# A change to a kernel

A Trainium2 kernel in raw Bass. Each change is traced through the code before it is run; then its result is given, and at the end why.

## The inputs

From the reference program:

~~~python
D_MODEL = 1024
BATCH = 1
SEQ = 512
DEPTH = 2
GRID_W = 64
D_MIX = D_MODEL
ATTN_WIDTH = D_MIX // 2
SSD_WIDTH = D_MIX - ATTN_WIDTH
HEAD_DIM = 64
N_Q_HEADS = ATTN_WIDTH // HEAD_DIM
N_KV_HEADS = 2
KV_WIDTH = N_KV_HEADS * HEAD_DIM
Q_BLOCK = 128
ROPE_THETA = 10000.0
ROPE_AXIS_DIM = HEAD_DIM // 2
SSD_HEAD_DIM = 64
SSD_HEADS = SSD_WIDTH // SSD_HEAD_DIM
SSD_GROUPS = 2
D_STATE = 128
D_CONV = 5
CONV_PAD = D_CONV // 2
CHUNK = 128
CONV_CH = SSD_WIDTH + 2 * SSD_GROUPS * D_STATE
DT_MIN = 0.001
DT_MAX = 0.1
D_IN_PROJ = ATTN_WIDTH + 2 * KV_WIDTH + SSD_WIDTH + CONV_CH + 2 * SSD_HEADS
D_FF = -(-8 * D_MODEL // (3 * 256)) * 256
EPS = 1e-6
DEPTH_2 = 1
HG_HEADS = 8
HG_HEAD_DIM = 128
HG_WIDTH = HG_HEADS * HG_HEAD_DIM
HG_CHUNK = 64
LRU_WIDTH = D_MODEL
LRU_HEADS = 8
LRU_HEAD_DIM = LRU_WIDTH // LRU_HEADS
LRU_CONV = 4
LRU_C = 8.0
CONV_WIDTH = D_MODEL
CONV_KERNEL = 31
N_BRANCH = 3
D_FF_2 = 2816
_first_inputs = second_inputs
_narrow_inputs = second_inputs
def setup_inputs(seed=0):
    out = dict(first_inputs(seed))
    for name, value in second_inputs(seed + 1).items():
        if name != "x":
            out[name + "_2"] = value
    return out
def setup_inputs(seed=0):
    import zlib
    import numpy as np
    out = dict(_drawn_inputs(seed))
    spreads = {}
    factors = {'q_norm_w': 8.0,
     'k_norm_w': 8.0,
     'cv_dw_b_2': 3.15,
     'cv_ln_g_2': 5.155,
     'cv_ln_b_2': 5.108}
    for name, (base, spread) in spreads.items():
        noise = np.random.default_rng([zlib.crc32(name.encode()), seed]).standard_normal(out[name].shape)
        drawn = base * np.exp(spread * noise) if base else spread * noise
        out[name] = __import__('jax').numpy.asarray(drawn.astype(out[name].dtype))
    for name, factor in factors.items():
        out[name] = (out[name] * factor).astype(out[name].dtype)
    return out
~~~

## The kernel

This version passes the check below. Parts that the changes do not touch are left out, as marked.

~~~python
import numpy as np
import concourse.bass as bass
from concourse import mybir
F32 = mybir.dt.float32
F32R = mybir.dt.float32r
U8 = mybir.dt.uint8
ALU = mybir.AluOpType
ACT = mybir.ActivationFunctionType
AX = mybir.AxisListType.X
P = 128
T = 512
D = 1024
DT = 8
FT = 22
NH = 8
CH = 4
RAW = 4
SPL = 4
LOOK = 3
SLOT = 1024
LEVELS = (64, 32, 16, 8, 4, 2, 1)
TAPS = 31
TINY = 2.0 ** -63
def plan():
    s = []
    def fm(name, i, c0, rows=((0, DT),)):
        for r0, nr in rows:
            s.append((name, i, r0, nr, c0, P))
    def tm(name, i, c0):
        for r0 in range(0, DT, 2):
# ... lines 31 to 43 stand in the diff
            fm("w_gate", l, j * P)
            fm("w_up", l, j * P)
        for j in range(DT):
# ... lines 47 to 92 left out
    def copy(self, *a, **k):
        return lambda e: e.copy(*a, **k)
    def activation(self, *a, **k):
        return lambda e: e.activation(*a, **k)
    def tensor_tensor(self, *a, **k):
        return lambda e: e.tensor_tensor(*a, **k)
    def tensor_scalar(self, *a, **k):
        return lambda e: e.tensor_scalar(*a, **k)
    def scalar_tensor_tensor(self, *a, **k):
        return lambda e: e.scalar_tensor_tensor(*a, **k)
# ... lines 103 to 106 left out
    def tensor_copy(self, *a, **k):
        return lambda e: e.tensor_copy(*a, **k)
# ... lines 109 to 116 left out
    def transpose(self, *a, **k):
        return lambda e: e.transpose(*a, **k)
class Engine:
    def __init__(self, sem):
        self.sem, self.n, self.queue, self.seen = sem, 0, [], {}
    def wait(self, *tokens):
        for sem, value in tokens:
            if self.seen.get(id(sem), 0) < value:
                self.seen[id(sem)] = value
                self.queue.append(lambda e, s=sem, v=value: e.wait_ge(s, v))
    def op(self, make):
        self.n += 1
        instruction = make(Record())
        self.queue.append(lambda e: instruction(e).then_inc(self.sem, 1))
        return (self.sem, self.n)
    def quiet(self, make):
        self.queue.append(make(Record()))
    def now(self):
        return (self.sem, self.n)
def build(nc, xkeep, stream, xin, vecs, consts, masks, rope, hbias, gates, out):
    slots = plan()
# ... lines 138 to 140 left out
    def sb(name, kib, shape, dt=F32):
        return nc.alloc_sbuf_tensor_at(name, [P] + shape, dt, offset=base + int(kib * K))
    X = sb("X", 0, [DT, T])
    WR = sb("WR", 16, [RAW, SLOT])
    WHI = sb("WHI", 32, [SPL, SLOT], F32R)
    WLO = sb("WLO", 48, [SPL, SLOT], F32R)
    CON = sb("CON", 64, [7, P])
    VEC = sb("VEC", 67.5, [nvec])
    MSK = sb("MSK", 71, [8, P], U8)
    MSF = sb("MSF", 74, [8, P])
# ... lines 151 to 155 left out
    QNS = sb("QNS", 72.5, [2])
    SQ = sb("SQ", 74, [2, T])
    HF = sb("HF", 78, [2, T])
    RS = sb("RS", 82, [T])
    HHI = sb("HHI", 84, [DT, T], F32R)
    HLO = sb("HLO", 100, [DT, T], F32R)
    YHI = sb("YHI", 116, [DT, T], F32R)
# ... lines 163 to 169 stand in the diff
    Z = sb("Z", 156, [CH, T])
    XBC = sb("XBC", 164, [DT, T])
# ... lines 172 to 177 left out
    RSM = sb("RSM", 206.0625, [4])
    RIN = sb("RIN", 206.125, [4])
# ... lines 180 to 206 stand in the diff
    GB = sb("GB", 12, [2, T])
    YL = sb("YL", 0, [DT, T])
# ... lines 209 to 211 left out
    CB = sb("CB", 156, [T])
# ... lines 213 to 215 left out
    CU = sb("CU", 164, [DT, T])
    VH = sb("VH", 180, [CH, D])
    MG = sb("MG", 180, [DT, T])
    QT = sb("QT", 196, [2, T])
    KT = sb("KT", 200, [2, T])
# ... lines 221 to 228 left out
    GM = sb("GM", 196, [T])
    GW = sb("GW", 198, [2, 256])
    LMU = sb("LMU", 196, [T])
    PS = [nc.alloc_psum_tensor(f"PS{i}", [P, 512], F32) for i in range(8)]
    IDN, ONES, BONES, TRIF, TRIB, UP, LOW = (CON[:, i, :] for i in range(7))
    def vec(name, i=0, n=1):
        return VEC[:, at[name] + i:at[name] + i + n]
    sems = {}
    def sem(name):
        sems[name] = nc.alloc_semaphore(name)
        return sems[name]
    pe, dve, act, pool = (Engine(sem(n)) for n in ("s_pe", "s_dve", "s_act", "s_pool"))
    sp = Engine(None)
    engines = (pe, dve, act, pool)
# ... lines 243 to 248 stand in the diff
        (g or sp).queue.append(lambda e: e.dma_start(dst, src).then_inc(s, 16))
# ... lines 250 to 259 stand in the diff
    act.wait(mask_bytes)
    offset, o = [], 0
    for _, _, _, nr, _, ncol in slots:
        offset.append(o)
        o += P * nr * ncol
    state = {"load": 0, "split": 0, "next": 0}
    raw_free, split_free, split_done = {}, {}, {}
# ... lines 267 to 274 left out
        src = stream[offset[i]:offset[i] + P * n].rearrange("(p n) -> p n", p=P)
        load(WR[:, i % RAW, 0:n], src, s_w[i % RAW], 0)
    def split_slot():
        i = state["split"]
        if i >= len(slots):
            return
        state["split"] += 1
        n = slots[i][3] * slots[i][5]
        raw, hi, lo = WR[:, i % RAW, 0:n], WHI[:, i % SPL, 0:n], WLO[:, i % SPL, 0:n]
        landed = (s_w[i % RAW], 16 * (i // RAW + 1))
        act.wait(landed)
        dve.wait(landed)
        if i >= SPL:
            act.wait(split_free[i - SPL])
            dve.wait(split_free[i - SPL])
        a = act.op(lambda e: e.copy(hi, raw))
        dve.wait(a)
        b = dve.op(lambda e: e.tensor_tensor(lo, raw, hi.bitcast(F32), ALU.subtract))
# ... lines 293 to 341 stand in the diff
        for r0, nr in rows:
            k, hi, lo = take(name, i, r0, c0)
            for r in range(nr):
                pe.wait(*ready[r0 + r])
                first, final = r0 + r == 0, r0 + r == rows[-1][0] + rows[-1][1] - 1
                mm(PS[b][:, :], hi[:, r, :], rhi[:, r0 + r, :], first, False)
                mm(PS[b][:, :], hi[:, r, :], rlo[:, r0 + r, :], False, False)
# ... lines 349 to 357 stand in the diff
        for r0 in range(0, DT, 2):
            k, hi, lo = take(name, i, r0, c0)
            for c in range(CH):
                for r in range(2):
                    pe.wait(*ready[r0 + r])
                    a, l = HHI[:, r0 + r, c * P:(c + 1) * P], HLO[:, r0 + r, c * P:(c + 1) * P]
                    first, final = r0 + r == 0, r0 + r == DT - 1
                    mm(PS[bs[c]][:, :], a, hi[:, r, :], first, False)
# ... lines 366 to 393 stand in the diff
        act.wait(*ready, *free)
        a = act.op(lambda e: e.copy(hi, src))
        dve.wait(a, *ready, *free)
        return a, dve.op(lambda e: e.tensor_tensor(lo, src, hi.bitcast(F32), ALU.subtract))
    def norm_split(w):
        for g in (act, dve):
            g.wait(*everything())
        rs = mean_square()
        ready, free = [], [(), ()]
        for j in range(DT):
            dve.wait(rs, *x_ready[j], *free[j % 2])
# ... lines 405 to 410 left out
    def norm_x(w):
        rs = mean_square()
        for j in range(DT):
            dve.wait(rs, *x_ready[j])
# ... lines 415 to 417 left out
    spills = [0]
    def spill():
        spills[0] += 1
        for r in x_ready:
            pool.wait(*r)
        return load(xkeep, X[:, :, :].rearrange("p a b -> p (a b)"), s_spill, 16 * spills[0], pool)
    def restore(*users):
        pool.wait(*users)
        for j in range(DT):
            x_ready[j] = [load(X[:, j, :], xkeep[:, j * T:(j + 1) * T], s_back[j], 16 * spills[0], pool)]
    def add_to_x(j, b, t, scale=1.0):
        dve.wait(t, *x_ready[j])
# ... lines 430 to 450 stand in the diff
    def rotated(j, raw, copied, w, done):
        dve_last = done[-1:]
        act.wait(copied, *dve_last)
# ... lines 454 to 464 left out
        for dst, plain, turned in ([(Q[:, j, :], None, 0)] if j < 4 else [(KD[:, 0, :], 1, 3), (KD[:, 1, :], 2, 4)]):
# ... lines 466 to 474 left out
            dve.wait(qn, t2, *done[-1:])
# ... lines 476 to 483 left out
    def attention(qk, v_ready, parts):
# ... lines 485 to 519 left out
        def values(half):
            h, q0 = half // 2, 256 * (half % 2)
            lo = 64 * (h % 2)
            b = bank("side")
            pe.wait(pt_done[2 * half], pt_done[2 * half + 1], *v_ready)
            for k in range(CH):
                t = mm(PS[b][lo:lo + 64, 0:256], V[:, k, 64 * (h // 4):64 * (h // 4) + 64], PT[:, half % 2, k, :],
                       k == 0, k == CH - 1, last=k == CH - 1)
            pt_free[half % 2] = (t,)
            a, l = split(YHI[lo:lo + 64, h // 2, q0:q0 + 256], YLO[lo:lo + 64, h // 2, q0:q0 + 256],
                         PS[b][lo:lo + 64, 0:256], (t,))
            freed(b, a, l)
            parts[h // 2] += [a, l]
# ... lines 533 to 543 left out
    def block1(l):
        cols = lambda name, i=0, n=1: VEC[:, at[name, l] + i:at[name, l] + i + n]
        for g in (dve, act, pool, pe, sp):
            g.wait(*everything())
# ... lines 548 to 553 left out
        ready = norm_split(at["nmix", l])
        dve.op(lambda e: e.tensor_scalar(QNS[:, 0:1], cols("qn"), 0.125, None, ALU.mult))
# ... lines 556 to 575 stand in the diff
        def v_out(b, t):
            act.wait(t)
            v_ready.append(act.op(lambda e: e.copy(V[:, :, :].rearrange("p a b -> p (a b)"), PS[b][:, :])))
            freed(b, v_ready[-1])
        def dt_out(b, t):
            dve.wait(t)
            v_ready.append(dve.op(lambda e: e.tensor_tensor(
# ... lines 583 to 643 stand in the diff
            t = g.op(make)
            for o_ in (dve, act):
# ... lines 646 to 659 left out
        step_ = sd(4)
# ... lines 661 to 671 left out
        ex = chain(act, lambda e: e.activation(EX[:, :, :, :].rearrange("p a b c -> p (a b c)"), PS[b][:, 0:320], ACT.Exp), t)
        freed(b, ex)
# ... lines 674 to 700 stand in the diff
            yield
# ... lines 702 to 708 stand in the diff
                xcd[d] = (t,)
                got.append((d, c, b, t))
            yield
            for d, c, b, t in got:
# ... lines 713 to 716 left out
                else:
                    dve.wait(prev[d])
                    s = dve.op(lambda e: e.tensor_tensor(
                        by_head(S[:, n, :]), by_head(S[:, n - 1, :]), heads_by(EX[:, 4, c, 8 * d:8 * d + 8]), ALU.mult))
                    dve.wait(s)
                    s = dve.op(lambda e: e.tensor_tensor(S[:, n, :], S[:, n, :], PS[b][:, :], ALU.add))
# ... lines 723 to 730 stand in the diff
                ts = mm(PS[bs][:, g * P:(g + 1) * P], XBC[:, 4 + g, c * P:(c + 1) * P], XBC[:, 6 + g, c * P:(c + 1) * P],
                        True, True, last=True)
            ras = []
            for d, tri, side_, M, RA, DEC, W, XC in ways:
                dve.wait(*ra_read[d])
# ... lines 736 to 741 left out
            dve.wait(ts, *ws, *w_read)
# ... lines 743 to 750 left out
            for d, tri, side_, M, RA, DEC, W, XC in ways:
# ... lines 752 to 759 left out
                for g, (b, t) in enumerate(bd):
                    act.wait(t, *ws)
# ... lines 762 to 766 left out
            ws = []
            for d, tri, side_, M, RA, DEC, W, XC in ways:
                dve.wait(decays[d], *both)
                for g in range(2):
# ... lines 771 to 777 stand in the diff
            for d in range(2):
                if (d, c) not in st:
# ... lines 780 to 783 left out
                for g in range(2):
                    t = mm(PS[b][:, 256 * g:256 * g + 256], XBC[:, 6 + g, c * P:(c + 1) * P], S[:, n, 256 * g:256 * g + 256],
                           True, True, last=True)
                offs.append((d, b, t))
            yb = bank()
            pe.wait(*ws, *xs_)
# ... lines 790 to 795 left out
            for d, b, t in offs:
                dve.wait(t, y, *sq)
# ... lines 798 to 836 left out
    def gated(dst, b, t, bias, tmp, free=()):
# ... lines 838 to 868 left out
    def recurrence(j, inputs, v_ready, parts, seen):
        f, k, q, g = inputs
        LF, HK, HQ, HGS = (B[:, j % 2, :] for B in (FB, KB, QB, GB))
        last = seen[-1]
        dve.wait(f, k, *last)
# ... lines 874 to 883 left out
        pool.wait(*last)
# ... lines 885 to 889 left out
        for c in range(CH):
            o = slice(c * P, (c + 1) * P)
            cb = dve.op(lambda e: e.tensor_tensor_scan(CB[:, o], ONES, LF[:, o], 0.0, ALU.mult, ALU.add))
        yield
# ... lines 894 to 901 stand in the diff
                nb = T // (2 * h)
                cbv, hd = blk(CB[:, :]), blk(HD[:, i % 2, :])
                if i >= 2:
                    dve.wait(*muls[i - 2])
# ... lines 906 to 910 left out
            n = i - 1
            if 0 <= n < nl:
# ... lines 913 to 926 stand in the diff
                sac = dve.op(lambda e: e.copy_predicated(
# ... lines 928 to 939 stand in the diff
                for c in range(CH):
                    t = mm(PS[b][:, c * P:(c + 1) * P], lhs[:, c * P:(c + 1) * P], rhs[:, c * P:(c + 1) * P], True, True,
                           last=c == CH - 1)
                prods[n] = (b, t)
            yield
        act.wait(*muls[nl - 1], *muls[nl - 2], cb)
# ... lines 946 to 954 left out
        used = (prods[nl - 1][1], prods[nl][1])
        dve.wait(eb, ek, *used)
        pool.wait(ek, *used)
# ... lines 958 to 974 left out
        act.wait(ta, tb, *last)
# ... lines 976 to 994 left out
        sq = act.op(lambda e: e.activation(SQ[:, 0, :], PS[bo][:, :], ACT.Square))
# ... lines 996 to 1009 left out
        parts[j] = split(YHI[:, j, :], YLO[:, j, :], HF[:, 0, :], (y,))
# ... lines 1011 to 1024 left out
        done[j] = act.op(lambda e: e.copy(CU[:, j, :], acc))
        yield
    sga_free = [(), ()]
    mg = {}
# ... lines 1029 to 1043 left out
        mg[j] = (y,)
    def lru(j, x, gw, gw_used, gelu, out_, last):
# ... lines 1046 to 1081 left out
        mu = act.op(lambda e: e.activation(GM[:, :], GM[:, :], ACT.Exp, scale=0.5))
        yield
        dve.wait(mu, u)
# ... lines 1085 to 1089 left out
        out_[j] = dve.op(lambda e: e.tensor_tensor(YL[:, j, :], GG[:, j % 2, :], GR[:, :], ALU.mult))
    def over_channels(src, ready):
        b = bank("side")
        for j in range(DT):
            pe.wait(*ready[j])
            t = mm(PS[b][:, :], ONES, src(j), j == 0, j == DT - 1, last=True)
        return b, t
    def block2():
        ffn(at["nf1"], "ffn1_w_in_2", "ffn1_w_in_2", "ffn1_w_out_2", 0, 2816, 0.5)
        for g in (dve, act, pool, pe, sp):
            g.wait(*everything())
# ... lines 1101 to 1105 left out
        lt = [pool.op(lambda e: e.memset(QT[:, :, :], 0.0))]
        for g in (dve, pe):
            g.wait(*lt)
        pool.wait(*lt)
        ready = norm_split(at["nmix2"])
        v_ready = []
        for g_ in range(2):
            for c, (b, t) in enumerate(product_tokens(m, 0, 2048 + 512 * g_, ready)):
                dve.wait(t, hb)
                v_ready.append(dve.op(lambda e: e.tensor_tensor(
                    VH[:, c, 512 * g_:512 * g_ + 512], PS[b][:, :], HB[:, 512 * g_:512 * g_ + 512], ALU.add)))
# ... lines 1117 to 1122 stand in the diff
                yield from conv_taps(j, cu[j], done)
        filler.append(all_taps())
        for j in range(8):
# ... lines 1126 to 1146 left out
            sq = act.op(lambda e: e.activation(QB[:, p, :], PS[bq][:, :], ACT.Sigmoid, bias=biased(j)))
            act.wait(tg)
# ... lines 1149 to 1151 left out
            dve.wait(sq, tq)
            q = dve.op(lambda e: e.scalar_tensor_tensor(QB[:, p, :], PS[bq][:, :], biased(j), QB[:, p, :], ALU.add, ALU.mult))
            freed(bq, q)
            dve.wait(sg, tg)
            g = dve.op(lambda e: e.scalar_tensor_tensor(GB[:, p, :], PS[bg][:, :], biased(24 + j), GB[:, p, :], ALU.add, ALU.mult))
# ... lines 1157 to 1163 stand in the diff
        gelu, yl, gw_used = {}, {}, [(), ()]
        sp.wait(*everything())
        for j in range(8):
# ... lines 1167 to 1171 left out
                act.wait(yl[j - 2])
            x = act.op(lambda e: e.activation(LX[:, j % 2, :], PS[b][:, :], ACT.Identity, bias=biased(32 + j)))
# ... lines 1174 to 1185 stand in the diff
            b, t = product("w_branch_2", 0, j * P, YHI, YLO, parts)
            merge(j, b, t, s, SGA[:, j % 2, :], True)
# ... lines 1188 to 1252 stand in the diff
        block1(l)
    norm_x(at["fnorm"])
# ... lines 1255 to 1257 left out
    for j in range(DT):
        sp.wait(*x_ready[j])
        load(out[:, j * T:(j + 1) * T], X[:, j, :], s_out, 0)
    sp.wait((s_out, 16 * DT))
# ... lines 1262 to 1276 left out
    masks = [(j // (2 * h) == t // (2 * h)) & (j % (2 * h) < h) & (t % (2 * h) >= h) for h in LEVELS] + [j == t]
    masks = np.stack(masks, 1).astype(np.float32)
# ... lines 1279 to 1285 left out
    turned = np.zeros((P, P), np.float32)
# ... lines 1287 to 1292 left out
    for src in (np.eye(P, dtype=np.float32), turned):
# ... lines 1294 to 1303 left out
    for name, i, r0, nr, c0, ncol in plan():
# ... lines 1305 to 1335 left out
    xin = np.ascontiguousarray(a["x"][0].T.reshape(DT, P, T).transpose(1, 0, 2))
    hbias = np.ascontiguousarray(np.broadcast_to(a["b_in_mix_2"][0, 2048:3072][None, :], (P, D)))
    gates = np.ascontiguousarray(a["lru_gate_w_2"][0].transpose(1, 2, 0, 3).reshape(8, P, 256))
    consts, masks, rope = shape_constants()
# ... lines 1340 to 1346 left out
    xkeep = nc.dram_tensor("xkeep", (P, DT * T), _mybir.dt.float32, kind="Internal").ap()
# ... lines 1348 to 1351 left out
~~~

## The check

Each version is built for the chip and then run in the instruction-level simulator with its race detector on. The run must end, and the outputs must be finite and agree with the reference within bounds. A version can fail by a data race, a semaphore race, a deadlock, NaN or inf, wrong values, a read of memory that it has not written, or a refusal by the build. The simulator fills memory that was never written with NaN and refuses most reads of bytes that still belong to an earlier tile.

## Change 1, to the kernel above

~~~diff
--- before.py
+++ after.py
@@ -31,13 +31,13 @@
             s.append((name, i, r0, 2, c0, 512))
     down = ((0, 8), (8, 8), (16, 6))
     for l in range(2):
+        for j in range(8):
+            fm("w_in", l, 1280 + j * P)
+        tm("w_in", l, 768)
+        fm("w_in", l, 2192)
         for j in (4, 0, 1, 2, 3):
             fm("w_in", l, j * P)
         fm("w_in", l, 640)
-        fm("w_in", l, 2192)
-        tm("w_in", l, 768)
-        for j in range(8):
-            fm("w_in", l, 1280 + j * P)
         for j in range(DT):
             fm("w_out", l, j * P)
         for j in range(FT):
@@ -163,7 +163,7 @@
     YLO = sb("YLO", 132, [DT, T], F32R)
     FHI = sb("FHI", 116, [FT, T], F32R)
     FLO = sb("FLO", 160, [FT, T], F32R)
-    RQ = sb("RQ", 0, [7, T])
+    RQ = sb("RQ", 0, [4, T])
     RT = sb("RT", 148, [5, P])
     COS = sb("COS", 150.5, [T])
     SIN = sb("SIN", 152.5, [T])
@@ -180,27 +180,28 @@
     DTR = sb("DTR", 206.25, [CH, 16])
     SGB = sb("SGB", 74, [4, T])
     RRS = sb("RRS", 82, [T])
-    XST = sb("XST", 84, [CH, T])
-    BT = sb("BT", 92, [CH, 256])
-    STF = sb("STF", 96, [3, T])
-    STB = sb("STB", 102, [3, T])
-    RAF = sb("RAF", 108, [8, P])
-    DEF = sb("DEF", 112, [8, P])
-    RAB = sb("RAB", 0, [8, P])
-    DEB = sb("DEB", 4, [8, P])
-    YB = sb("YB", 8, [T])
-    SD = sb("SD", 10, [7, CH, 16])
-    EX = sb("EX", 12, [5, CH, 16])
-    DTE = sb("DTE", 13.5, [CH, 16])
-    SS = sb("SS", 14, [2, 8])
-    WF = sb("WF", 148, [8, P])
-    WB = sb("WB", 152, [8, P])
-    XCF = sb("XCF", 74, [T])
-    XCB = sb("XCB", 76, [T])
-    XCD = sb("XCD", 78, [T])
-    MF = sb("MF", 80, [2, P])
-    MB = sb("MB", 81, [2, P])
-    YA = sb("YA", 82, [T])
+    XST = XBC
+    BT = sb("BT", 8, [CH, 256])
+    XCD = sb("XCD", 12, [T])
+    XCE = sb("XCE", 14, [T])
+    MF = sb("MF", 12, [2, P])
+    MB = sb("MB", 13, [2, P])
+    STF = sb("STF", 124, [3, T])
+    SD = sb("SD", 130, [7, CH, 16])
+    STB = sb("STB", 140, [3, T])
+    EX = sb("EX", 146, [5, CH, 16])
+    DTE = sb("DTE", 147.25, [CH, 16])
+    SS = sb("SS", 147.5, [2, 8])
+    RAF = sb("RAF", 84, [8, P])
+    DEF = sb("DEF", 88, [8, P])
+    RAB = sb("RAB", 92, [8, P])
+    DEB = sb("DEB", 96, [8, P])
+    WF = sb("WF", 100, [8, P])
+    WB = sb("WB", 104, [8, P])
+    XCF = sb("XCF", 108, [T])
+    XCB = sb("XCB", 110, [T])
+    YA = sb("YA", 112, [T])
+    YB = sb("YB", 114, [T])
     FB = sb("FB", 0, [2, T])
     KB = sb("KB", 4, [2, T])
     QB = sb("QB", 8, [2, T])
@@ -243,6 +244,7 @@
     s_con, s_rope, s_hb, s_out = sem("s_con"), sem("s_rope"), sem("s_hb"), sem("s_out")
     s_spill = sem("s_spill")
     s_back = [sem(f"s_back{i}") for i in range(DT)]
+    s_x = [sem(f"s_x{i}") for i in range(DT)]
     s_gw = [sem(f"s_gw{i}") for i in range(2)]
     s_w = [sem(f"s_w{i}") for i in range(RAW)]
     def load(dst, src, s, value, g=None):
@@ -250,10 +252,10 @@
         return (s, value)
     def everything():
         return [g.now() for g in engines]
-    load(X[:, :, :], xin, s_con, 0)
     load(VEC[:, :], vecs, s_con, 0)
     load(CON[:, :, :], consts, s_con, 0)
-    con = load(MSF[:, :, :], masks, s_con, 64)
+    x_ready = [[load(X[:, j, :], xin[:, j, :], s_x[j], 16, act)] for j in range(DT)]
+    con = load(MSF[:, :, :], masks, s_con, 48)
     for g in engines:
         g.wait(con)
     mask_bytes = dve.op(lambda e: e.tensor_copy(MSK[:, :, :], MSF[:, :, :]))
@@ -293,49 +295,64 @@
         raw_free[i] = (a, b)
         split_done[i] = (a, b)
         load_slot()
+    def advance():
+        while state["split"] < state["next"] + LOOK and (state["split"] < SPL or state["split"] - SPL in split_free):
+            if state["split"] >= len(slots):
+                return
+            split_slot()
     for _ in range(RAW):
         load_slot()
-    for _ in range(LOOK):
-        split_slot()
+    advance()
     def take(name, i, r0, c0):
         k = state["next"]
         state["next"] += 1
         s = slots[k]
         assert s[:3] + (s[4],) == (name, i, r0, c0), (s, name, i, r0, c0)
-        split_slot()
+        advance()
         pe.wait(*split_done[k])
         nr, ncol = s[3], s[5]
         n = nr * ncol
         hi = WHI[:, k % SPL, 0:n].rearrange("p (r c) -> p r c", r=nr)
         lo = WLO[:, k % SPL, 0:n].rearrange("p (r c) -> p r c", r=nr)
         return k, hi, lo
+    def release(k, t):
+        split_free[k] = t
+        advance()
     bank_free = {i: [] for i in range(8)}
     turn = {"main": 0, "side": 0}
+    held = set()
     def bank(kind="main"):
-        b = turn[kind] % 4 + (0 if kind == "main" else 4)
-        turn[kind] += 1
+        first = 0 if kind == "main" else 4
+        b = next(b for b in (first + (turn[kind] + i) % 4 for i in range(4)) if b not in held)
+        turn[kind] = b - first + 1
+        held.add(b)
         pe.wait(*bank_free[b])
         return b
     def freed(b, *tokens):
+        held.discard(b)
         bank_free[b] = list(tokens)
     def mm(out_, lhsT, rhs, start, stop, last=False, **k):
         make = lambda e: e.matmul(out_, lhsT, rhs, start=start, stop=stop, **k)
         return pe.op(make) if last else pe.quiet(make)
     def transpose(out_, in_):
         return pe.op(lambda e: e.transpose(out_, in_, IDN))
-    side_work, filler = [], []
+    side_work, other_work, filler = [], [], []
+    flip = [0]
     def pump(n=1):
         for _ in range(n):
-            if not side_work:
+            flip[0] += 1
+            chains = [w for w in (side_work, other_work) if w]
+            if not chains:
                 return
-            if next(side_work[0], "end") == "end":
-                side_work.pop(0)
+            w = chains[flip[0] % len(chains)]
+            if next(w[0], "end") == "end":
+                w.pop(0)
     def fill(n=1):
         for _ in range(n):
             if filler and next(filler[0], "end") == "end":
                 filler.pop(0)
     def finish():
-        while side_work:
+        while side_work or other_work:
             pump()
     def product(name, i, c0, rhi, rlo, ready, rows=((0, DT),)):
         b = bank()
@@ -349,9 +366,24 @@
                 t = mm(PS[b][:, :], lo[:, r, :], rhi[:, r0 + r, :], False, final, last=r == nr - 1)
                 if r % 2 and r < nr - 1:
                     pump()
-            split_free[k] = t
+            release(k, t)
             pump()
         return b, t
+    def product_group(columns_, ready):
+        bs, ks = [], []
+        for name, i, c0 in columns_:
+            bs.append(bank())
+            ks.append(take(name, i, 0, c0))
+        ts = [None] * len(bs)
+        for r in range(DT):
+            pe.wait(*ready[r])
+            for n, (b, (k, hi, lo)) in enumerate(zip(bs, ks)):
+                mm(PS[b][:, :], hi[:, r, :], HHI[:, r, :], r == 0, False)
+                mm(PS[b][:, :], hi[:, r, :], HLO[:, r, :], False, False)
+                ts[n] = mm(PS[b][:, :], lo[:, r, :], HHI[:, r, :], False, r == DT - 1, last=r == DT - 1)
+        for (k, _, _), t in zip(ks, ts):
+            release(k, t)
+        return list(zip(bs, ts))
     def product_tokens(name, i, c0, ready):
         bs = [bank() for _ in range(CH)]
         ts = [None] * CH
@@ -366,28 +398,36 @@
                     mm(PS[bs[c]][:, :], a, lo[:, r, :], False, False)
                     ts[c] = mm(PS[bs[c]][:, :], l, hi[:, r, :], False, final, last=r == 1)
                 pump()
-            split_free[k] = ts[CH - 1]
+            release(k, ts[CH - 1])
         return list(zip(bs, ts))
-    x_ready = [[] for _ in range(DT)]
     rs_free = [[]]
     def inverse_root(dst, src, n, eps, *ready):
         act.wait(*ready)
         t = act.op(lambda e: e.activation(dst, src, ACT.Ln, bias=eps, scale=1.0 / n))
         act.wait(t)
         return act.op(lambda e: e.activation(dst, dst, ACT.Exp, scale=-0.5))
+    squares = {"bank": None, "used": []}
+    def begin_squares(*after):
+        act.wait(*after)
+        squares["bank"], squares["used"] = bank("side"), []
+    def square(j):
+        used, b = squares["used"], squares["bank"]
+        act.wait(*x_ready[j], *used[j - 2:j - 1] if j >= 2 else ())
+        t = act.op(lambda e: e.activation(SQ[:, j % 2, :], X[:, j, :], ACT.Square))
+        yield
+        pe.wait(t)
+        used.append(mm(PS[b][:, :], ONES, SQ[:, j % 2, :], j == 0, j == DT - 1, last=True))
     def mean_square():
-        b = bank("side")
-        for j in range(DT):
-            act.wait(*x_ready[j])
-            if j >= 2:
-                act.wait(used[j - 2])
-            else:
-                used = [] if j == 0 else used
-            t = act.op(lambda e, j=j: e.activation(SQ[:, j % 2, :], X[:, j, :], ACT.Square))
-            pe.wait(t)
-            used.append(mm(PS[b][:, :], ONES, SQ[:, j % 2, :], j == 0, j == DT - 1, last=True))
+        if squares["bank"] is None:
+            begin_squares()
+            for j in range(DT):
+                for _ in square(j):
+                    pass
+        finish()
+        b = squares["bank"]
+        squares["bank"] = None
         act.wait(*rs_free[0])
-        t = inverse_root(RS[:, :], PS[b][:, :], D, vec("eps"), used[-1])
+        t = inverse_root(RS[:, :], PS[b][:, :], D, vec("eps"), squares["used"][-1])
         freed(b, t)
         return t
     def split(hi, lo, src, ready, free=()):
@@ -430,21 +470,24 @@
         x_ready[j] = [dve.op(lambda e: e.scalar_tensor_tensor(X[:, j, :], PS[b][:, :], scale, X[:, j, :],
                                                               ALU.mult, ALU.add))]
         freed(b, x_ready[j][0])
+        side_work.append(square(j))
     def ffn(w, gate, up, down, i, up0, scale):
         ready = norm_split(w)
         parts, sg_free, af_free = [], [(), ()], [(), ()]
+        early = product_group([(n, i, c + j * P) for j in range(2) for n, c in ((gate, 0), (up, up0))], ready)
         for j in range(FT):
-            bg, tg = product(gate, i, j * P, HHI, HLO, ready)
+            bg, tg = early[2 * j] if j < 2 else product(gate, i, j * P, HHI, HLO, ready)
             act.wait(tg, *sg_free[j % 2])
             s = act.op(lambda e: e.activation(SQ[:, j % 2, :], PS[bg][:, :], ACT.Silu))
             freed(bg, s)
-            bu, tu = product(up, i, up0 + j * P, HHI, HLO, ready)
+            bu, tu = early[2 * j + 1] if j < 2 else product(up, i, up0 + j * P, HHI, HLO, ready)
             dve.wait(s, tu, *af_free[j % 2])
             m = dve.op(lambda e: e.tensor_tensor(HF[:, j % 2, :], SQ[:, j % 2, :], PS[bu][:, :], ALU.mult))
             sg_free[j % 2] = (m,)
             freed(bu, m)
             parts.append(split(FHI[:, j, :], FLO[:, j, :], HF[:, j % 2, :], (m,)))
             af_free[j % 2] = parts[-1]
+        begin_squares(*sg_free[0], *sg_free[1])
         for j in range(DT):
             b, t = product(down, i, j * P, FHI, FLO, parts, ((0, 8), (8, 8), (16, 6)))
             add_to_x(j, b, t, scale)
@@ -556,20 +599,46 @@
         dve.wait(dve.now())
         for g in (act, dve):
             g.wait(kept, *ready[-1], dve.now())
-        done = []
-        for n, j in enumerate((4, 0, 1, 2, 3)):
-            b, t = product("w_in", l, j * P, HHI, HLO, ready)
+        z_done, x_done, sg_used = [], [], [(), ()]
+        first = product_group([("w_in", l, 1280 + j * P) for j in range(4)], ready)
+        for j in range(8):
+            b, t = first[j] if j < 4 else product("w_in", l, 1280 + j * P, HHI, HLO, ready)
             act.wait(t)
-            a = act.op(lambda e: e.copy(RQ[:, n, :], PS[b][:, :]))
+            w = lambda k: cols("cw", 8 * k + j)
+            y = act.op(lambda e: e.activation(XBC[:, j, :], PS[b][:, :], ACT.Identity, bias=cols("cb", j), scale=w(2)))
+            for k, s in ((0, -2), (1, -1), (3, 1), (4, 2)):
+                o0, o1 = max(0, -s), T - max(0, s)
+                dve.wait(y)
+                y = dve.op(lambda e: e.scalar_tensor_tensor(
+                    XBC[:, j, o0:o1], PS[b][:, o0 + s:o1 + s], w(k), XBC[:, j, o0:o1], ALU.mult, ALU.add))
+            freed(b, y)
+            act.wait(y, *sg_used[j % 2])
+            g = act.op(lambda e: e.activation(SGB[:, j % 2, :], XBC[:, j, :], ACT.Sigmoid))
+            dve.wait(g)
+            x_done.append(dve.op(lambda e: e.tensor_tensor(XBC[:, j, :], XBC[:, j, :], SGB[:, j % 2, :], ALU.mult)))
+            sg_used[j % 2] = (x_done[-1],)
+        for c, (b, t) in enumerate(product_tokens("w_in", l, 768, ready)):
+            act.wait(t, *sg_used[c % 2])
+            g = act.op(lambda e: e.activation(SGB[:, c % 2, :], PS[b][:, :], ACT.Sigmoid))
+            dve.wait(g)
+            z_done.append(dve.op(lambda e: e.tensor_tensor(Z[:, c, :], SGB[:, c % 2, :], PS[b][:, :], ALU.mult)))
+            sg_used[c % 2] = (z_done[-1],)
+            freed(b, z_done[-1])
+        v_ready, done, raw_used = [], [], {}
+        def raw_tile(n, c0):
+            b, t = product("w_in", l, c0, HHI, HLO, ready)
+            while n >= 4 and n - 4 not in raw_used:
+                pump()
+            act.wait(t, *(raw_used[n - 4] if n >= 4 else ()))
+            a = act.op(lambda e: e.copy(RQ[:, n % 4, :], PS[b][:, :]))
             freed(b, a)
-            side_work.append(rotated(j, RQ[:, n, :], a, QNS[:, 0:1] if j < 4 else cols("kn"), done))
-        v_ready = []
-        to_tokens = []
+            return a
         def tokens(n, copied, after):
             b = bank("side")
             pe.wait(copied)
             for c in range(CH):
-                t = transpose(PS[b][:, c * P:(c + 1) * P], RQ[:, n, c * P:(c + 1) * P])
+                t = transpose(PS[b][:, c * P:(c + 1) * P], RQ[:, n % 4, c * P:(c + 1) * P])
+            raw_used[n] = (t,)
             yield
             after(b, t)
             yield
@@ -583,61 +652,68 @@
                 DTR[:, :, :], PS[b][:, :].rearrange("p (c h) -> p c h", c=CH)[:, :, 112:128],
                 cols("dtb", 0, 16).unsqueeze(1).to_broadcast([P, CH, 16]), ALU.add)))
             freed(b, v_ready[-1])
-        for n, c0, after in ((5, 640, v_out), (6, 2192, dt_out)):
-            b, t = product("w_in", l, c0, HHI, HLO, ready)
-            act.wait(t)
-            a = act.op(lambda e: e.copy(RQ[:, n, :], PS[b][:, :]))
-            freed(b, a)
-            side_work.insert(1, tokens(n, a, after))
+        def rotate(n, j, copied):
+            yield from rotated(j, RQ[:, n % 4, :], copied, QNS[:, 0:1] if j < 4 else cols("kn"), done)
+            raw_used[n] = (done[-1],)
         parts = [[] for _ in range(DT)]
+        states = {}
+        def ssd_first():
+            for g in (act, dve):
+                g.wait(*x_done, *z_done, *v_ready)
+            yield from ssd_states(cols, turned, states)
         def attend():
             yield from attention(done[-1:], v_ready, parts)
+        turned = tokens_first(x_done)
+        a = raw_tile(0, 2192)
+        other_work.append(tokens(0, a, dt_out))
+        other_work.append(ssd_first())
+        for n, j in enumerate((4, 0, 1, 2, 3)):
+            a = raw_tile(1 + n, j * P)
+            side_work.append(rotate(1 + n, j, a))
+        a = raw_tile(6, 640)
+        side_work.append(tokens(6, a, v_out))
         side_work.append(attend())
-        z_done, x_done = [], []
-        for c, (b, t) in enumerate(product_tokens("w_in", l, 768, ready)):
-            act.wait(t)
-            z_done.append(act.op(lambda e: e.copy(Z[:, c, :], PS[b][:, :])))
-            freed(b, z_done[-1])
-        for j in range(8):
-            b, t = product("w_in", l, 1280 + j * P, HHI, HLO, ready)
-            act.wait(t)
-            w = lambda k: cols("cw", 8 * k + j)
-            y = act.op(lambda e: e.activation(XBC[:, j, :], PS[b][:, :], ACT.Identity, bias=cols("cb", j), scale=w(2)))
-            for k, s in ((0, -2), (1, -1), (3, 1), (4, 2)):
-                o0, o1 = max(0, -s), T - max(0, s)
-                dve.wait(y)
-                y = dve.op(lambda e: e.scalar_tensor_tensor(
-                    XBC[:, j, o0:o1], PS[b][:, o0 + s:o1 + s], w(k), XBC[:, j, o0:o1], ALU.mult, ALU.add))
-            freed(b, y)
-            x_done.append(y)
-        while len(side_work) > 1:
+        while other_work:
             pump()
-        other = ssd(cols, z_done + x_done, parts)
-        going = True
-        while going or side_work:
-            for _ in range(2):
-                going = going and next(other, "end") != "end"
-            pump()
+        for g in (act, dve):
+            g.wait(pe.now())
+        other_work.append(ssd(cols, x_done, parts, states))
+        finish()
         restore(*everything())
+        begin_squares(*everything())
         for j in range(DT):
             b, t = product("w_out", l, j * P, YHI, YLO, parts)
             add_to_x(j, b, t)
-        for g in (dve, act, pool, pe):
+        for g in (dve, act, pool):
             g.wait(*everything())
         ffn(at["nffn", l], "w_gate", "w_up", "w_down", l, 0, 1.0)
-    def ssd(cols, inputs, parts):
-        start = everything()
-        for g in (dve, act):
-            g.wait(*start)
+    def tokens_first(inputs):
+        pe.wait(*inputs)
+        bs = []
+        for c in range(CH):
+            b = bank("side")
+            for i in range(4):
+                t = transpose(PS[b][:, i * P:(i + 1) * P], XBC[:, i, c * P:(c + 1) * P])
+            bs.append(b)
+        act.wait(t)
+        dve.wait(t)
         done = []
-        for src in (Z[:, :, :], XBC[:, 0:4, :], XBC[:, 4:8, :]):
-            act.wait(*inputs, *done)
-            s = act.op(lambda e: e.activation(SGB[:, :, :], src, ACT.Sigmoid))
-            yield
-            dve.wait(s)
-            done = [dve.op(lambda e: e.tensor_tensor(src, src, SGB[:, :, :], ALU.mult))]
-        silu = done
-        yield
+        for c, b in enumerate(bs):
+            if c % 2:
+                done.append(act.op(lambda e: e.copy(XST[:, c, :], PS[b][:, :])))
+            else:
+                done.append(dve.op(lambda e: e.tensor_copy(XST[:, c, :], PS[b][:, :])))
+            freed(b, done[-1])
+        for c in range(2):
+            b = bank("side")
+            for n in range(2):
+                for i in range(2):
+                    t = transpose(PS[b][:, (2 * n + i) * P:(2 * n + i + 1) * P], XBC[:, 4 + i, (2 * c + n) * P:(2 * c + n + 1) * P])
+            act.wait(t)
+            done.append(act.op(lambda e: e.copy(BT[:, 2 * c:2 * c + 2, :].rearrange("p a b -> p (a b)"), PS[b][:, :])))
+            freed(b, done[-1])
+        return done
+    def ssd_states(cols, turned, out_):
         sd = lambda i: SD[:, i, :, :]
         def chain(g, make, *also):
             g.wait(*also)
@@ -674,27 +750,13 @@
         for d in range(2):
             dte = chain(dve, lambda e: e.tensor_tensor(
                 DTE[:, :, 8 * d:8 * d + 8], step_[:, :, 8 * d:8 * d + 8], EX[:, d, :, 8 * d:8 * d + 8], ALU.mult))
-        pe.wait(*silu)
-        for c in range(CH):
-            b = bank()
-            for i in range(4):
-                t = transpose(PS[b][:, i * P:(i + 1) * P], XBC[:, i, c * P:(c + 1) * P])
-            b2 = bank()
-            for i in range(2):
-                t = transpose(PS[b2][:, i * P:(i + 1) * P], XBC[:, 4 + i, c * P:(c + 1) * P])
-            yield
-            act.wait(t)
-            a = act.op(lambda e: e.copy(XST[:, c, :], PS[b][:, :]))
-            freed(b, a)
-            tok = act.op(lambda e: e.copy(BT[:, c, :], PS[b2][:, 0:256]))
-            freed(b2, tok)
         by_head = lambda x: x.rearrange("p (h d) -> p h d", h=8)
         st, prev, xcd = {}, [None, None], [(), ()]
-        XD = (XCD, XCF)
+        XD = (XCD, XCE)
         for n in range(3):
             banks = []
             for d, c in ((0, n), (1, 3 - n)):
-                dve.wait(tok, dte, *xcd[d])
+                dve.wait(*turned, dte, *xcd[d])
                 x = dve.op(lambda e: e.tensor_tensor(
                     by_head(XD[d][:, :]), by_head(XST[:, c, :]), heads_by(DTE[:, c, 8 * d:8 * d + 8]), ALU.mult))
                 banks.append((d, c, x))
@@ -702,7 +764,7 @@
             got = []
             for d, c, x in banks:
                 b = bank()
-                pe.wait(x, tok)
+                pe.wait(x, *turned)
                 for g in range(2):
                     t = mm(PS[b][:, 256 * g:256 * g + 256], BT[:, c, g * P:(g + 1) * P], XD[d][:, 256 * g:256 * g + 256],
                            True, True, last=True)
@@ -723,8 +785,11 @@
                 freed(b, s)
                 prev[d] = s
                 st[d, c + 1 if d == 0 else c - 1] = (S, n, s)
+        out_.update(st=st, tok=turned, step=step_, sd=sd, by_head=by_head, last=[xcd[0][0], xcd[1][0], prev[0], prev[1]])
+    def ssd(cols, inputs, parts, o):
+        st, tok, step_, sd, by_head = o["st"], o["tok"], o["step"], o["sd"], o["by_head"]
         ways = ((0, TRIF, UP, MF, RAF, DEF, WF, XCF), (1, TRIB, LOW, MB, RAB, DEB, WB, XCB))
-        ra_read, w_read, ws, sq, y_out = [(), ()], list(xcd[1]), [], (), []
+        ra_read, w_read, ws, sq, y_out = [(), ()], o["last"], [], (), []
         for c in range(CH):
             bs = bank()
             for g in range(2):
@@ -771,7 +836,7 @@
                     ws.append(dve.op(lambda e: e.tensor_tensor(
                         W[:, 4 * g:4 * g + 4, :], DEC[:, 4 * g:4 * g + 4, :],
                         M[:, g, :].unsqueeze(1).to_broadcast([P, 4, P]), ALU.mult)))
-            dve.wait(tok, *y_out)
+            dve.wait(*tok, *y_out)
             y = dve.op(lambda e: e.tensor_tensor(by_head(YA[:, :]), by_head(XST[:, c, :]), heads_by(cols("dsk", 0, 8)), ALU.mult))
             yield
             offs = []
@@ -894,8 +959,9 @@
         dve.wait(cb, q)
         pool.wait(k)
         nl = len(LEVELS)
-        subs, exps, muls, prods = {}, {}, {}, {}
-        for i in range(nl + 4):
+        exps, muls, prods = {}, {}, {}
+        QTS, KTS = (QT[:, 0, :], QT[:, 1, :], SQ[:, 1, :]), (KT[:, 0, :], KT[:, 1, :], HF[:, 1, :])
+        for i in range(nl + 5):
             if i < nl:
                 h = LEVELS[i]
                 blk = lambda x: x.rearrange("p (n w) -> p n w", w=2 * h)
@@ -913,14 +979,14 @@
                 h = LEVELS[n]
                 blk = lambda x: x.rearrange("p (n w) -> p n w", w=2 * h)
                 hd = blk(HD[:, n % 2, :])
-                qt, kt, qv, kv = blk(QT[:, n % 2, :]), blk(KT[:, n % 2, :]), blk(HQ), blk(HK)
-                free = prods[n - 2][1:] if n >= 2 else ()
+                qt, kt, qv, kv = blk(QTS[n % 3]), blk(KTS[n % 3]), blk(HQ), blk(HK)
+                free = prods[n - 3][1:] if n >= 3 else last
                 dve.wait(exps[n][0], *free)
                 pool.wait(exps[n][1], *free)
                 a = dve.op(lambda e: e.tensor_tensor(qt[:, :, h:2 * h], qv[:, :, h:2 * h], hd[:, :, h:2 * h], ALU.mult))
                 c_ = pool.op(lambda e: e.tensor_tensor(kt[:, :, 0:h], kv[:, :, 0:h], hd[:, :, 0:h], ALU.mult))
                 muls[n] = (a, c_)
-            n = i - 3
+            n = i - 4
             if 0 <= n <= nl:
                 b, t = prods[n]
                 dve.wait(t, sac)
@@ -928,12 +994,12 @@
                     SAC[:, :, :], MSK[:, n, :].unsqueeze(1).to_broadcast([P, CH, P]),
                     PS[b][:, :].rearrange("p (c t) -> p c t", c=CH)))
                 freed(b, sac)
-            n = i - 2
+            n = i - 3
             if 0 <= n <= nl:
                 b = bank("side")
                 if n < nl:
                     pe.wait(*muls[n])
-                    lhs, rhs = KT[:, n % 2, :], QT[:, n % 2, :]
+                    lhs, rhs = KTS[n % 3], QTS[n % 3]
                 else:
                     pe.wait(k, q)
                     lhs, rhs = HK, HQ
@@ -1117,6 +1183,10 @@
                 freed(b, v_ready[-1])
         for g in (act, dve):
             g.wait(kept, *ready[-1], *v_ready)
+        act.op(lambda e: e.copy(SQ[:, 1, :], QT[:, 0, :]))
+        lt = [act.op(lambda e: e.copy(HF[:, 1, :], QT[:, 0, :]))]
+        for g in (dve, pool, pe):
+            g.wait(*lt)
         parts, seen, cu, done = [None] * 8, [()], [], {}
         def all_taps():
             for j in range(8):
@@ -1157,7 +1227,7 @@
             freed(bg, g)
             side_work.append(recurrence(j, (f, k, q, g), v_ready, parts, seen))
             if j:
-                fill(2)
+                fill(5)
         finish()
         for g in (dve, act, pool):
             g.wait(*everything())
@@ -1174,12 +1244,12 @@
             freed(b, x)
             finish()
             side_work.append(lru(j, x, gw, gw_used, gelu, yl, [yl[j - 1]] if j else []))
-            fill(1)
+            fill(2)
             b, t = product(m, 0, 5120 + j * P, HHI, HLO, ready)
             act.wait(t)
             gelu[j] = act.op(lambda e: e.activation(GG[:, j % 2, :], PS[b][:, :], ACT.Gelu_apprx_tanh, bias=biased(40 + j)))
             freed(b, gelu[j])
-            fill(1)
+            fill(2)
             b, t = product(m, 0, 8192 + j * P, HHI, HLO, ready)
             s = branch_gate(0, j, b, t)
             fill(2)
@@ -1188,65 +1258,71 @@
             sga_free[j % 2] = mg[j]
             fill(1)
         finish()
+        while filler:
+            fill()
         free = [pe.now()]
         parts = [split(YHI[:, j, :], YLO[:, j, :], YL[:, j, :], (yl[j],), free) for j in range(8)]
         restore(*(parts[-1]), dve.now(), act.now(), pe.now())
+        cen, scaled = [], []
+        def center():
+            b, t = over_channels(lambda j: CU[:, j, :], [(done[j],) for j in range(8)])
+            yield
+            act.wait(t, dve.now(), pe.now())
+            mu = act.op(lambda e: e.activation(LMU[:, :], PS[b][:, :], ACT.Copy, scale=1.0 / D))
+            freed(b, mu)
+            for j in range(8):
+                dve.wait(mu, done[j])
+                cen.append(dve.op(lambda e: e.tensor_tensor(CU[:, j, :], CU[:, j, :], LMU[:, :], ALU.subtract)))
+                if j % 2:
+                    yield
+            bv = bank("side")
+            used = []
+            for j in range(8):
+                act.wait(cen[j], *(used[j - 2:j - 1] if j >= 2 else []))
+                sq = act.op(lambda e: e.activation(SQ[:, j % 2, :], CU[:, j, :], ACT.Square))
+                yield
+                pe.wait(sq)
+                used.append(mm(PS[bv][:, :], ONES, SQ[:, j % 2, :], j == 0, j == 7, last=True))
+            yield
+            r = inverse_root(RS[:, :], PS[bv][:, :], D, vec("eps5"), used[-1])
+            freed(bv, r)
+            yield
+            for j in range(8):
+                dve.wait(r, cen[j])
+                scaled.append(dve.op(lambda e: e.tensor_tensor(CU[:, j, :], CU[:, j, :], RS[:, :], ALU.mult)))
+                if j % 2:
+                    yield
+        side_work.append(center())
         for j in range(8):
             b, t = product(m, 0, 8192 + D + j * P, HHI, HLO, ready)
             s = branch_gate(1, j, b, t)
-            fill(1)
             b, t = product("w_branch_2", 1, j * P, YHI, YLO, parts)
             merge(j, b, t, s, SGA[:, j % 2, :], False)
             sga_free[j % 2] = mg[j]
-            fill(2)
+        finish()
         free = [pe.now()]
-        while filler:
-            fill()
-        for g in (dve, act):
-            g.wait(*everything())
-        sgs = []
-        def gate(j):
+        sgs, parts = [], []
+        act.wait(*mg[7], *done.values())
+        for j in range(8):
+            dve.wait(scaled[j])
+            act.wait(scaled[j])
+            y = act.op(lambda e: e.activation(CU[:, j, :], CU[:, j, :], ACT.Silu, bias=vec("cvn", j), scale=vec("cvg", j)))
+            parts.append(split(YHI[:, j, :], YLO[:, j, :], CU[:, j, :], (y,), free))
+        for j in range(8):
             b, t = product(m, 0, 8192 + 2 * D + j * P, HHI, HLO, ready)
             act.wait(t)
             sgs.append(act.op(lambda e: e.activation(GHT[:, j, :], PS[b][:, :], ACT.Sigmoid, bias=biased(80 + j))))
             freed(b, sgs[-1])
-        b, t = over_channels(lambda j: CU[:, j, :], [(done[j],) for j in range(8)])
-        act.wait(t)
-        mu = act.op(lambda e: e.activation(LMU[:, :], PS[b][:, :], ACT.Copy, scale=1.0 / D))
-        freed(b, mu)
-        gate(0)
-        gate(1)
-        cen, used = [], []
-        for j in range(8):
-            dve.wait(mu, done[j])
-            cen.append(dve.op(lambda e: e.tensor_tensor(CU[:, j, :], CU[:, j, :], LMU[:, :], ALU.subtract)))
-        bv = bank("side")
-        for j in range(8):
-            act.wait(cen[j], *(used[j - 2:j - 1] if j >= 2 else []))
-            sq = act.op(lambda e: e.activation(SQ[:, j % 2, :], CU[:, j, :], ACT.Square))
-            pe.wait(sq)
-            used.append(mm(PS[bv][:, :], ONES, SQ[:, j % 2, :], j == 0, j == 7, last=True))
-        r = inverse_root(RS[:, :], PS[bv][:, :], D, vec("eps5"), used[-1])
-        freed(bv, r)
-        for j in range(2, 8):
-            gate(j)
-        parts = []
-        act.wait(*free)
-        for j in range(8):
-            dve.wait(r, cen[j])
-            y = dve.op(lambda e: e.tensor_tensor(CU[:, j, :], CU[:, j, :], RS[:, :], ALU.mult))
-            act.wait(y)
-            y = act.op(lambda e: e.activation(CU[:, j, :], CU[:, j, :], ACT.Silu, bias=vec("cvn", j), scale=vec("cvg", j)))
-            parts.append(split(YHI[:, j, :], YLO[:, j, :], CU[:, j, :], (y,), free))
         for j in range(8):
             b, t = product("w_branch_2", 2, j * P, YHI, YLO, parts)
             merge(j, b, t, sgs[j], GHT[:, j, :], False)
         free = [pe.now()]
         parts = [split(YHI[:, j, :], YLO[:, j, :], MG[:, j, :], mg[j], free) for j in range(8)]
+        begin_squares(*everything())
         for j in range(8):
             b, t = product("w_out_mix_2", 0, j * P, YHI, YLO, parts)
             add_to_x(j, b, t)
-        for g in (dve, act, pool, pe):
+        for g in (dve, act, pool):
             g.wait(*everything())
         ffn(at["nf2"], "ffn2_w_in_2", "ffn2_w_in_2", "ffn2_w_out_2", 0, 2816, 0.5)
     for l in range(2):
~~~

### Trace

1. Hunks in order.
   - plan: order of `w_in` slots.
   - SBUF map: RQ 7 to 4 rows; `XST = XBC`; BT, XCD, XCE, MF, MB in X's 0–16 KiB; STF, SD, STB, EX, DTE, SS inside YHI/YLO; RAF to YB inside HHI/HLO.
   - X loads: eight, on `s_x[j]`, act queue; `con` 64 to 48.
   - `advance`/`release`: weight splits. `held`: PSUM banks. `other_work`: second generator chain. `product_group`: four banks, four slots.
   - `begin_squares`/`square`: SQ, one side bank.
   - ffn: first four products grouped.
   - block1: reordered, `tokens_first`, `ssd_states` apart from `ssd`.
   - recurrence: three QT/KT buffers, SQ[1] and HF[1] added.
   - block2: zero copies, fill counts, `center`, gates, waits removed.

2. Loads. s_con now carries VEC, CON and MSF: 3 × 16 = 48, matching `con`. Each X row has its own semaphore with one increment of 16, and `square` waits `*x_ready[j]`. The Trainium skill warns about DMAs sharing a semaphore when a partial count is awaited; 48 is the full count. MSF (74–78) shares bytes with SQ, and `act.wait(mask_bytes)` precedes any SQ write. Closed.

3. Slots. `product_group` makes takes k to k+3 before any release. Does `split_done[k+3]` exist? Splitting k+3 needs k-1 in `split_free`, and all earlier products released theirs; next+LOOK permits it at the first take. At the very start slots 0–2 are split, and take 0 splits slot 3. Slot k+4 waits for release of k, which calls `advance`. Take order: 1280 j=0..3, then 4..7, tm 768, 2192, then 4,0,1,2,3, then 640: this is the plan. The ffn group gives gate0, up0, gate1, up1, also the plan. Every token waited on is created before the wait is queued, so no cycle arises here.

4. Banks. `next(...)` has no default, so four held banks would stop the build. `product_group` takes all four main banks with no pump; each is freed before a fifth is requested (ffn j=0,1; block1 j=0..3). `product_tokens` takes four and pumps, but both chains are empty then: `mean_square` ran `finish()` and nothing was appended since. With `raw_tile`, one bank plus two in `got` is three. In `tokens_first`, four side banks are taken with none held, then freed before BT's. Bank use in the left-out parts of attention and ssd cannot be counted.

5. Squares. At square(2), `used[0:1]` is the matmul that read SQ[0]; at square(7), `used[5:6]`. Generators run in sequence in one list, so `used` has j entries when square(j) starts. `x_ready[j]` is read lazily, after `add_to_x` replaced it. Silu values in SQ: `begin_squares(*sg_free[0], *sg_free[1])` waits their DVE readers. X is overwritten by the next layer only after `rs`, which waits the last square's matmul. The removed `pe` from the pre-ffn waits: PE writes only PSUM, guarded by `bank_free`, and reads under `ready`. Closed.

6. block1, first part. SGB uses rows 0 and 1 only, 74–78, with `sg_used` alternating; z and x share the list. Can `rotated` reuse these scratch bytes before z_done[3]? The fifth side bank, in the BT step, waits the DVE copy of c=0, queued after z_done[3]. PE passes that wait before any raw tile, and `copied` waits PE. The skill gives VectorE a strict FIFO, so the wait covers z_done. Closed.

7. The alias. XST[c] overwrites XBC row c, while all four rows feed every c. The 16 transposes go to four banks first; `act.wait(t)` and `dve.wait(t)` use the last one, and the skill says matmuls complete in program order. A transpose is such an instruction. XBC rows 4–7 are not overwritten. BT: bank column (2n+i)·128 lands in chunk 2c+n, half i. Consumers wait `*turned`. BT, XCD and XCE lie over X; act and dve wait `kept`, the spill, before this phase.

8. RQ ring. n=4 reuses tile 0: the loop pumps until `raw_used[0]`, set by `tokens(0)`; n=5 needs rotate(1); n=6 needs rotate(2). All are already queued, so the loop ends. `tokens(0)` runs first in `other_work`, so `ssd_first` sees the dt token in `v_ready`. `tokens(6)` precedes `attend`, so V's token is in the list when `attend` starts.

9. Map sums. STF 124–130, SD 130–131.75, STB 140–146, EX 146–147.25, DTE to 147.5, SS to 147.5625, below RT at 148. Attention writes YHI[0..3] (116–124) and YLO[0..3] (132–140): disjoint. RAF to YB span 84–116, over HHI/HLO; before ssd, `g.wait(pe.now())` for act and dve follows the last raw product. That wait also covers MF/MB over XCD.

10. Does ssd's output clobber its own state? YHI[4] is STF[0], and STF[0] is read for chunk 1. If results were split into YHI[4..7] after each chunk, chunk 0 would spoil it. Those lines (798–836) are left out. The exact fit of the states into rows 4–7 suggests one write-out after the loop. This remains open, as the largest doubt.

11. Recurrence. muls[n] at i=n+1 waits prods[n-3], created at i=n. prods[n] comes at i=n+3, the select at i=n+4; the last is n=7 at i=11, inside range(12). One side bank is held at a time, since the select frees before the next take. For n<3, `free` is `last`. `used` names prods[6] and prods[7], and PE order covers prods[5] in buffer 2.

12. Never-written halves. Matmuls read whole SQ[1] and HF[1] while only half-blocks are written. The act copies bring zeros from QT, memset by pool; act waited `everything()` in `norm_split`, after the memset. pe, dve and pool wait `lt`, the later copy. Recurrence's own square uses SQ[0] and its split HF[0]. Other scratch use in left-out lines cannot be checked.

13. center. Filler is drained first, so `done[0..7]` exist. `act.wait(t, dve.now(), pe.now())` orders LMU, SQ and RS after earlier readers. SQ alternates with `used[j-2:j-1]`; merges get SGA as operand. `finish()` ends it before `scaled[j]` is used. The removed all-engine wait is replaced by `act.wait(*mg[7], *done.values())`, which by FIFO covers DVE reads through the last SGA merge, ahead of GHT writes. YHI writes wait `free`. The next `begin_squares(*everything())` covers RS and SQ again.

14. Weighing. No printed line yields a race, missing token, unwritten read or exhausted bank set. The riskiest new access is `XST = XBC`, closed by the waits on the final transpose. The unseen write-out order of step 10 is a remaining way to fail, as a race or wrong values; the fit of the states into rows 4–7 argues against it. The forecast is a pass.

Verdict before the run: it passes the check (chance of passing: 75 in 100).

### Result

The version passed the check.

## Why change 1 passed

A near version failed with a data race:

~~~text
PsumBankConflict: PSUM bank conflict (core 0): DVE READ(PS7) and the earlier PE WRITE(PS7) both use PSUM bank 7, partitions 0-31, and nothing orders them: the earlier instruction is PE instruction #430 and engine DVE is only synchronized with PE instructions through #412.
Prior Instruction I-1996 :  PE Matmult out=[dt.float32@PS7_set+384:[[512, 128], [1, 128]]] in=[dt.float32@CON_53_set:[[896, 128], [1, 128]], dt.float32@XBC_77_set+1792:[[4096, 128], [1, 128]]] start_tensor_calc=True stop_tensor_calc=True is_transpose=True tile_size=(128, 128) tile_position=(0, 0)  update:S[s_pe]++1
[cut]
~~~

From that version to this one (the hunks that bear on the fault; 7 others are left out):

~~~diff
--- before.py
+++ after.py
@@ -320,10 +321,14 @@
     bank_free = {i: [] for i in range(8)}
     turn = {"main": 0, "side": 0}
+    held = set()
     def bank(kind="main"):
-        b = turn[kind] % 4 + (0 if kind == "main" else 4)
-        turn[kind] += 1
+        first = 0 if kind == "main" else 4
+        b = next(b for b in (first + (turn[kind] + i) % 4 for i in range(4)) if b not in held)
+        turn[kind] = b - first + 1
+        held.add(b)
         pe.wait(*bank_free[b])
         return b
     def freed(b, *tokens):
+        held.discard(b)
         bank_free[b] = list(tokens)
     def mm(out_, lhsT, rhs, start, stop, last=False, **k):
@@ -656,7 +661,8 @@
             for g in (act, dve):
                 g.wait(*x_done, *z_done, *v_ready)
-            yield from ssd_states(cols, x_done, states)
+            yield from ssd_states(cols, turned, states)
         def attend():
             yield from attention(done[-1:], v_ready, parts)
+        turned = tokens_first(x_done)
         a = raw_tile(0, 2192)
         other_work.append(tokens(0, a, dt_out))
@@ -682,5 +688,31 @@
             g.wait(*everything())
         ffn(at["nffn", l], "w_gate", "w_up", "w_down", l, 0, 1.0)
-    def ssd_states(cols, inputs, out_):
+    def tokens_first(inputs):
+        pe.wait(*inputs)
+        bs = []
+        for c in range(CH):
+            b = bank("side")
+            for i in range(4):
+                t = transpose(PS[b][:, i * P:(i + 1) * P], XBC[:, i, c * P:(c + 1) * P])
+            bs.append(b)
+        act.wait(t)
+        dve.wait(t)
+        done = []
+        for c, b in enumerate(bs):
+            if c % 2:
+                done.append(act.op(lambda e: e.copy(XST[:, c, :], PS[b][:, :])))
+            else:
+                done.append(dve.op(lambda e: e.tensor_copy(XST[:, c, :], PS[b][:, :])))
+            freed(b, done[-1])
+        for c in range(2):
+            b = bank("side")
+            for n in range(2):
+                for i in range(2):
+                    t = transpose(PS[b][:, (2 * n + i) * P:(2 * n + i + 1) * P], XBC[:, 4 + i, (2 * c + n) * P:(2 * c + n + 1) * P])
+            act.wait(t)
+            done.append(act.op(lambda e: e.copy(BT[:, 2 * c:2 * c + 2, :].rearrange("p a b -> p (a b)"), PS[b][:, :])))
+            freed(b, done[-1])
+        return done
+    def ssd_states(cols, turned, out_):
         sd = lambda i: SD[:, i, :, :]
         def chain(g, make, *also):
@@ -719,29 +751,4 @@
             dte = chain(dve, lambda e: e.tensor_tensor(
                 DTE[:, :, 8 * d:8 * d + 8], step_[:, :, 8 * d:8 * d + 8], EX[:, d, :, 8 * d:8 * d + 8], ALU.mult))
-        pe.wait(*inputs)
-        bs = []
-        for c in range(2):
-            b = bank()
-            for n in range(2):
-                for i in range(2):
-                    t = transpose(PS[b][:, (2 * n + i) * P:(2 * n + i + 1) * P], XBC[:, 4 + i, (2 * c + n) * P:(2 * c + n + 1) * P])
-            bs.append((b, t))
-            yield
-        for c, (b, t) in enumerate(bs):
-            act.wait(t)
-            tok = act.op(lambda e: e.copy(BT[:, 2 * c:2 * c + 2, :].rearrange("p a b -> p (a b)"), PS[b][:, :]))
-            freed(b, tok)
-        bs = []
-        for c in range(CH):
-            b = bank("side")
-            for i in range(4):
-                t = transpose(PS[b][:, i * P:(i + 1) * P], XBC[:, i, c * P:(c + 1) * P])
-            bs.append(b)
-        yield
-        for c, b in enumerate(bs):
-            act.wait(t)
-            tok = act.op(lambda e: e.copy(XST[:, c, :], PS[b][:, :]))
-            freed(b, tok)
-        yield
         by_head = lambda x: x.rearrange("p (h d) -> p h d", h=8)
         st, prev, xcd = {}, [None, None], [(), ()]
~~~

The easiest place to break was side-bank sharing: `side_work` and `other_work` now run interleaved, and both can take banks with `bank("side")`.

The near version's `bank` only rotated, so PE waited only for tokens from a bank's last `freed`. A bank handed out and not yet freed carried stale tokens. Its `ssd_states`, running inside `other_work`, took four side banks in a row and so reached every one of PS4 to PS7.

The message names such a write: a transpose into `PS7_set+384` from `XBC_77_set+1792`. Since 1792 = 3·512 + 2·128, this is i = 3, c = 2. The near version's copies out of these banks ran on act, so the DVE reader likely belongs to the other chain; the part of the message shown does not name it. DVE was synchronized through PE #412, and the write was #430.

Two edits close this. `if b not in held` skips a bank until `held.discard(b)`. `turned = tokens_first(x_done)` takes the four banks before either chain has work. `held` alone, with the old block and one side bank held, would exhaust `next(...)` (not run).

The rule comes from the message and the Trainium skill's PSUM page: two engines on one bank and quadrant must be ordered. The kernel before the change was safe here: its ssd block took main banks by `bank()`.

On a chip. No chip run of this version is shown, and a pass in the simulator leaves that open.

The trace in hindsight. The forecast was right. Step 4 came nearest to deciding it: "four side banks are taken with none held" is true, since `mean_square` freed its side bank and no chain had work yet. It treated `held` only as a way to run out of banks and never said that it stops one chain from overwriting a bank the other still reads. Step 14 named `XST = XBC` as the riskiest access instead. Steps 4, 10 and 12 left doubts on left-out lines: banks in attention and ssd, the write-out over `STF`, and scratch use of SQ and HF. The pass settles these for the simulator only.

To carry over. When two generator chains start to interleave over one rotating bank pool, check that a bank handed out and not yet freed cannot be handed out again, and that no step asks for the whole pool while the other chain holds a bank.
